# A change to a kernel

A Trainium2 kernel in raw Bass. Each change is traced through the code before it is run; then its result is given, and at the end why.

## The inputs

From the reference program:

~~~python
D_MODEL = 1024
BATCH = 1
SEQ = 256
DEPTH = 2
POOL_WINDOWS = (2, 4, 8, 16)
POOL_GROUP = 128
POOL_WIDTH = POOL_GROUP * len(POOL_WINDOWS)
ATTN_HEADS = 8
HEAD_DIM = 64
ATTN_WIDTH = ATTN_HEADS * HEAD_DIM
MOBA_BLOCK = 256
MOBA_TOPK = 3
Q_CHUNK = 64
RNN_BLOCKS = 10
RNN_BLOCK = 128
RNN_WIDTH = RNN_BLOCKS * RNN_BLOCK
RNN_CONV = 4
RG_C = 8.0
D_FF = 2816
FFN_CONV = 3
EPS = 1e-6
NEG_INF = -1e30
N_EVEN = (DEPTH + 1) // 2
N_ODD = DEPTH // 2
DEPTH_2 = 1
N_BRANCH = 4
D_MIX = D_MODEL // N_BRANCH
HEAD_A = 64
H_A = D_MIX // HEAD_A
LORA_W = 32
LORA_A = 32
LORA_V = 32
LORA_G = 64
LNX_EPS = 64e-5
CHUNK = 128
GROUP_B = 64
G_B = D_MIX // GROUP_B
CONV_K = 3
GROUP_D = 16
G_D = D_MIX // GROUP_D
N_STATE = 64
D_FF_2 = 4 * D_MODEL
LN_EPS = 1e-5
A_COLS = 3 * D_MIX + LORA_W + LORA_A + LORA_G
B_COLS = 2 * D_MIX
C_COLS = 3 * D_MIX
D_COLS = D_MIX
GATE_COLS = N_BRANCH * D_MODEL
OFF_B = A_COLS
OFF_C = OFF_B + B_COLS
OFF_D = OFF_C + C_COLS
OFF_G = OFF_D + D_COLS
def setup_inputs(seed=0):
    out = dict(first_inputs(seed))
    for name, value in second_inputs(seed + 1).items():
        if name != "x":
            out[name + "_2"] = value
    return out
def setup_inputs(seed=0):
    import zlib
    import numpy as np
    out = dict(_drawn_inputs(seed))
    spreads = {}
    factors = {'pa_q_gain': 5.107,
     'pa_k_gain': 5.546,
     'rg_conv_b': 2.992,
     'rg_b_a': 64.0,
     'rg_b_x': 47.717,
     'ffn_conv_b': 5.204,
     'rwkv_w2_2': 8.0,
     'rwkv_a0_2': 8.0,
     'rwkv_a2_2': 4.32,
     'rwkv_kk_2': 26.56,
     'rwkv_ka_2': 6.289,
     'rwkv_rk_2': 3.112,
     'rwkv_lnx_w_2': 8.0,
     'rwkv_lnx_b_2': 64.0,
     'sg_ln_w_2': 8.0,
     'sg_ln_b_2': 64.0,
     'sg_bs_2': 7.443,
     's5_a_re_2': 64.0,
     's5_a_im_2': 64.0,
     's5_b_re_2': 64.0,
     's5_b_im_2': 64.0,
     's5_c_re_2': 64.0,
     's5_c_im_2': 64.0,
     's5_log_dt_2': 64.0}
    for name, (base, spread) in spreads.items():
        noise = np.random.default_rng([zlib.crc32(name.encode()), seed]).standard_normal(out[name].shape)
        drawn = base * np.exp(spread * noise) if base else spread * noise
        out[name] = __import__('jax').numpy.asarray(drawn.astype(out[name].dtype))
    for name, factor in factors.items():
        out[name] = (out[name] * factor).astype(out[name].dtype)
    return out
~~~

## The kernel

This version passes the check below. Parts that the changes do not touch are left out, as marked.

~~~python
from contextlib import ExitStack
import concourse.bass as bass
import numpy as np
from concourse import mybir
F32 = mybir.dt.float32
F32R = mybir.dt.float32r
ALU = mybir.AluOpType
ACT = mybir.ActivationFunctionType
AX = mybir.AxisListType.X
MUL, ADD, SUB, MAX, MIN = ALU.mult, ALU.add, ALU.subtract, ALU.max, ALU.min
T = 256
TWO_PI = 6.283185307179586
# ... lines 13 to 35 left out
def const_arrays():
# ... lines 37 to 43 left out
    lo = np.where(k[:, :128] <= q, k[:, :128] - q, -1e34)
    hi = np.where(k <= q + 128, k - (q + 128), -1e34)
# ... lines 46 to 61 left out
    st = np.zeros((128, 4, 8))
# ... lines 63 to 100 left out
    for at in ATTN:
# ... lines 102 to 121 left out
    for at in PLAN:
# ... lines 123 to 143 left out
NR, NS, AHEAD = 9, 7, 5
# ... lines 145 to 148 left out
        self.sem, self.n, self.at = sem, 0, {}
    def up(self, key, by=1):
        self.n += by
        self.at[key] = self.n
        return self.sem, by
    def alias(self, key):
        self.at[key] = self.n
    def wait_ge(self, e, key=None):
        if not Signal.dry:
            v, k = self.n if key is None else self.at[key], (id(e), id(self))
            if Signal.passed.get(k, 0) < v:
                Signal.passed[k] = v
                e.wait_ge(self.sem, v)
class Blank:
    def then_inc(self, *_):
        return self
# ... lines 165 to 168 left out
def build(nc, d, out):
    with ExitStack() as ctx:
        cnt = [0]
        def alloc(stack, name, shape, dt=F32):
            cnt[0] += 1
            return stack.enter_context(nc.sbuf_tensor(f"{name}_{cnt[0]}", shape, dt))
        def signal(name):
            return Signal(ctx.enter_context(nc.semaphore("s_" + name)))
        ps = [ctx.enter_context(nc.psum_tensor(f"ps{i}", [128, 512], F32)) for i in range(8)]
        cst = alloc(ctx, "cst", [128, NCONST])
        vec = alloc(ctx, "vec", [128, NVEC])
        x = alloc(ctx, "x", [128, 8, T])
        hh = alloc(ctx, "hh", [128, 8, T + 64], F32R)
        hl = alloc(ctx, "hl", [128, 8, T + 64], F32R)
        rw4 = alloc(ctx, "raw", [128, 4, T])
        raw = [rw4[:, i, :] for i in range(4)]
        alloc(ctx, "fill", [128, 56])
        whi = [alloc(ctx, f"whi{i}", [128, 8, 128], F32R) for i in range(NS)]
        st = ExitStack()
        ring = [alloc(st, f"ring{i}", [128, 8, 128]) for i in range(NR)]
        st.close()
        wlo = [alloc(ctx, f"wlo{i}", [128, 8, 128], F32R) for i in range(NR)]
        rst = alloc(ctx, "rst", [128, T])
        sqa = alloc(ctx, "sqa", [128, T])
        sqt = alloc(ctx, "sqt", [128, 3, T])
        shw = alloc(ctx, "shw", [128, 3])
        dmy = alloc(ctx, "dmy", [128, 1])
        cosT = alloc(ctx, "cosT", [128, 8, T])
        sinT = alloc(ctx, "sinT", [128, 8, T])
        s5p = alloc(ctx, "s5p", [128, 20, 8])
        mod = alloc(ctx, "mod", [128, 48])
        gsc = alloc(ctx, "gsc", [128, 2, 8])
        cf = alloc(ctx, "cf", [128, 8, 10])
        sc32 = alloc(ctx, "sc32", [128, 8, 32])
        mrow = alloc(ctx, "mrow", [128, 512])
        st = ExitStack()
        u = alloc(st, "u", [128, 4, 16 + T])
        qk = alloc(st, "qk", [128, 8, T])
        sq = alloc(st, "sq", [128, 4, T])
        vf = alloc(st, "vf", [128, 4, T])
        vt = alloc(st, "vt", [128, 2, 512])
        alloc(st, "fill", [128, 48])
        pah = alloc(st, "pah", [128, 8, T], F32R)
        pal = alloc(st, "pal", [128, 8, T], F32R)
        ta = alloc(st, "ta", [128, 16 + T])
        tb = alloc(st, "tb", [128, 16 + T])
        pw = alloc(st, "pw", [128, 4, 128])
        gq = alloc(st, "gq", [128, 1])
        cst2 = alloc(st, "cst2", [128, 1408])
        L = alloc(st, "L", [128, 8, 384])
        PT = alloc(st, "PT", [128, 8, 384])
        sm = alloc(st, "sm", [128, 8, 8])
        tk = alloc(st, "tk", [128, 3, 4])
        iv = alloc(st, "iv", [128, 2, 16])
        ivk = alloc(st, "ivk", [128, 2, 2, 128])
# ... lines 224 to 231 stand in the diff
        pw_ = [alloc(st, "w", [128, 4, T])] * 2
        ptmp = [alloc(st, "tmp", [128, T])] * 2
        st.close()
        st = ExitStack()
        gate = alloc(st, "gate", [128, 10, T])
        xr = alloc(st, "xr", [128, 10, T])
        rr = alloc(st, "rr", [128, 10, T])
        ii = alloc(st, "ii", [128, 10, T])
        alloc(st, "fill", [128, 56])
        yh = alloc(st, "yh", [128, 10, T], F32R)
        yl = alloc(st, "yl", [128, 10, T], F32R)
        wab = alloc(st, "wab", [128, 20, 128])
        xl = alloc(st, "xl", [128, 3, T])
        sc = alloc(st, "sc", [128, 4, T])
# ... lines 246 to 253 stand in the diff
        pw_[1] = alloc(st, "w", [128, 4, T])
        ptmp[1] = alloc(st, "tmp", [128, T])
        st.close()
        st = ExitStack()
# ... lines 258 to 262 left out
        lo_ = alloc(st, "lo", [128, T])
        omu, mid, en = (alloc(st, n, [128, 8]) for n in ("omu", "mid", "en"))
        s2 = ExitStack()
        KT, VT = (alloc(s2, n, [128, 2, 256]) for n in ("KT", "VT"))
        N, NR_, MK = (alloc(s2, n, [128, 2, 4, 128]) for n in ("N", "NR", "MK"))
        bp = alloc(s2, "bp", [128, 2, 2, 8, 64])
        cp = alloc(s2, "cp", [128, 2, 8, 128])
        z5 = alloc(s2, "z", [128, 2, 2, T])
        s2.close()
        s2 = ExitStack()
        cb, cc_ = (alloc(s2, "c" + n, [128, 2, T]) for n in "bc")
        gu = alloc(s2, "gu", [128, 2, T])
        gv = alloc(s2, "gv", [128, 2, T])
        me = alloc(s2, "me", [128, 2, T])
        ws = alloc(s2, "ws", [128, 4, 128])
        bs_ = alloc(s2, "bs", [128, 4, 128])
        gvT = alloc(s2, "gvT", [128, 2, 256])
        alloc(s2, "fill", [128, 16])
        mgh = alloc(s2, "mgh", [128, 8, T], F32R)
        mgl = alloc(s2, "mgl", [128, 8, T], F32R)
        bd = alloc(s2, "bd", [128, 2, 2, 64])
        cd = alloc(s2, "cd", [128, 2, 8, 16])
        cc = alloc(s2, "cc", [128, 2, 8, 16])
        s2.close()
# ... lines 287 to 294 stand in the diff
              sqt[:, 0:2, :].rearrange("p a t -> p (a t)").rearrange("p (h t) -> p h t", h=4)]
        def v4(a):
# ... lines 297 to 309 left out
        def C(name, lo=0, hi=None):
            n = dict(CONSTS)[name]
            return cst[:, COFF[name] + lo:COFF[name] + (n if hi is None else hi)]
# ... lines 313 to 320 left out
        number, turn = {}, {}
        for n, (w, m, k, nk) in enumerate(order):
# ... lines 323 to 326 left out
        def chunks(w, m, nk):
            got, k = [], 0
            for n in split8(nk):
                got.append((number[w, m, k], k, n))
                k += n
            return got
        def tail(w, m, nk=8):
            return chunks(w, m, nk)[-1][0]
        gslot, turns, before, held = {}, 0, {}, [None] * 3
# ... lines 336 to 348 left out
        high, low, through = signal("high"), signal("low"), signal("through")
        square, sum_v, sum_g, stat = signal("square"), signal("sum_dve"), signal("sum_pool"), signal("stat")
        mean, root, scaled, hhigh, hlow = (signal(n) for n in ("mean", "root", "scaled", "hhigh", "hlow"))
        modded, resid, plain, shifted = signal("modded"), signal("resid"), signal("plain"), signal("shifted")
        ada_pe, ada_act, ada_dve = signal("ada_pe"), signal("ada_act"), signal("ada_dve")
        par_act, par_dve = signal("s5par_act"), signal("s5par_dve")
        at_pe, at_act, at_dve, at_pool = signal("attn_pe"), signal("attn_act"), signal("attn_dve"), signal("attn_pool")
        ff_act, ff_dve = signal("ffn_act"), signal("ffn_dve")
        rg_pe, rg_act, rg_dve, rg_pool = signal("rg_pe"), signal("rg_act"), signal("rg_dve"), signal("rg_pool")
        mx_act, mx_dve = signal("mix_act"), signal("mix_dve")
# ... lines 359 to 363 left out
        where = {}
# ... lines 365 to 370 left out
        def first(n):
            return chunks(*EARLY[n][0], 8)[0][0]
        def qk_tile(c):
            j = c % 4
            return c - 4, j // 2, 2 * (j % 2) + (c > 7)
        def pair(a, b):
            return lambda k: (a[:, k, :], b[:, k, :])
        def tensor_program(e):
            freed = {}
            held = set()
            spin = [0]
            def mm(o, l, r, start=True, stop=True):
                return e.matmul(o, l, r, start=start, stop=stop)
            def take(key):
                while spin[0] % 8 in held:
                    spin[0] += 1
                b = spin[0] % 8
                spin[0] += 1
                if b in freed:
                    s, ev = freed.pop(b)
                    s.wait_ge(e, ev)
                held.add(b)
                where[key] = b
                return ps[b]
            def give(key, s, ev):
                b = where[key]
                held.discard(b)
                freed[b] = s, ev
            def linear(w, ms, of, nk, need, rows=range(8)):
                outs = [take((w, m))[:, 0:T] for m in ms]
                for parts in zip(*(chunks(w, m, nk) for m in ms)):
                    k, n = parts[0][1:]
                    for i, q in enumerate(rows[0:n]):
                        need(k + q)
                        rh, rl = of(k + q)
                        for (c, _, _), o in zip(parts, outs):
                            low.wait_ge(e, c if c or q > 3 else "half")
                            j = turn[c] % NS
                            mm(o, whi[j][:, q, :], rh, k + i == 0, False)
                            mm(o, whi[j][:, q, :], rl, False, False)
# ... lines 411 to 416 stand in the diff
                c = width(n)
                outs = [take(at)[:, 0:c] for at in EARLY[n]]
                for k in range(8):
                    hlow.wait_ge(e, (n, k))
                    for (w, m), o in zip(EARLY[n], outs):
                        at = tail(w, m)
                        low.wait_ge(e, at)
                        j = turn[at] % NS
                        mm(o, whi[j][:, k, :], hh[:, k, 0:c], k == 0, False)
                        mm(o, whi[j][:, k, :], hl[:, k, 0:c], False, False)
                        t = mm(o, wlo[at % NR][:, k, :], hh[:, k, 0:c], False, k == 7)
                        if k == 7:
                            t.then_inc(*through.up(at))
                    if k < 7:
                        t.then_inc(*plain.up((n, k)))
                    if k == 1:
                        stats(n)
            def stats(n):
                p = take(("stat", n))
                (sum_g if n else sum_v).wait_ge(e, (n, 6))
                mm(p[:, 0:T], ones, sqa[:, :], True, False)
                square.wait_ge(e, (n, 7))
                mm(p[:, 0:T], ones, sqt[:, 2, :], False).then_inc(*stat.up(n))
# ... lines 440 to 446 stand in the diff
                            also(m)
            ada = {"n": 0, "late": None}
            def mod_step():
# ... lines 450 to 452 left out
                if k == 0:
                    take(("ada", r))
                p = ps[where["ada", r]]
                for z in range(2):
                    c = number["ada_w", n, z]
                    landed[c % NR].wait_ge(e, c)
                    ada_dve.wait_ge(e, "sc32")
                    for y in range(2):
                        g = 2 * z + y
                        t = mm(p[32 * g:32 * g + 32, :], sc32[:, k, :], ring[c % NR][:, 4 * y:4 * y + 4, :], k == 0, k == 7)
                    t.then_inc(*through.up(c))
# ... lines 464 to 466 left out
            def mod_turn():
                r, ada["late"] = ada["late"], None
                if r is not None:
                    p = take(("mod", r))
                    ada_act.wait_ge(e, r)
                    for q in range(4):
                        t = e.transpose(p[:, q * 128:q * 128 + 128], mrow[:, q * 128:q * 128 + 128], ident)
                    t.then_inc(*ada_pe.up(r))
                    give(("mod", r), ada_dve, ("mod", r))
            def pool_attn():
                def column(c):
                    linear("pa_w_in", [c], pair(hh[:, :, 0:T], hl[:, :, 0:T]), 8, lambda k: hlow.wait_ge(e, (0, k)))
                    if c < 4:
                        give(("pa_w_in", c), at_dve, ("u", c))
                    elif c < 12:
                        give(("pa_w_in", c), at_act, ("qk", c - 4))
                    else:
                        give(("pa_w_in", c), at_act, ("v", c - 12))
                    if c == 8:
                        row_stats()
                def row_stats():
                    p = take(("stat", 0))
# ... lines 489 to 548 left out
                def values_of(j):
                    p = take(("o", j))
# ... lines 551 to 558 left out
                    give(("o", j), at_dve, ("pal", 4 + j))
# ... lines 560 to 562 left out
                        column(at)
                    else:
                        part[at[0]](*at[1:])
                def also(m):
                    if m == 2:
                        mod_turn()
                residual(1, "pa_w_out", 8, pair(pah, pal), lambda k: at_dve.wait_ge(e, ("pal", k)), also, (4, 5, 6, 3, 2, 7, 1, 0))
            def conv_ffn(l):
                w = f"ffn_w_in{l}"
                n = 2 * l + 1
                early(n)
                for i, at in enumerate(EARLY[n]):
                    give(at, ff_dve, (l, "lift", i))
                project(w, [23, 2], n)
                give((w, 23), ff_dve, (l, "g", 1))
                give((w, 2), ff_dve, (l, "u", 2))
                for m in range(2, 22):
                    if m > 2:
                        project(w, [m], n)
                        give((w, m), ff_dve, (l, "u", m))
                    project(w, [m + 22], n)
                    give((w, m + 22), ff_dve, (l, "g", m))
                    if m in ADA_IN[l]:
                        mod_step()
                    if m == 4:
# ... lines 588 to 594 stand in the diff
                    wab_in.wait_ge(e, "all")
                    rg_dve.wait_ge(e, ("x", m))
                    mm(p[:, 0:T], wab[:, m, :], xr[:, m, :])
# ... lines 598 to 619 left out
                outs = [take(("rg_w_out", m)) for m in range(8)]
                at = [(k, m) for k in range(8) for m in range(8)] + [(k, m) for m in range(8) for k in (8, 9)]
                for k, m in at:
                    c = number["rg_w_out", 0, k]
                    j = turn[c] % NS
                    low.wait_ge(e, c)
                    rg_dve.wait_ge(e, ("yl", k))
                    o, a, z = outs[m][:, 0:T], whi[j][:, m, :], wlo[c % NR][:, m, :]
                    mm(o, a, yh[:, k, :], k == 0, False)
                    mm(o, a, yl[:, k, :], False, False)
                    t = mm(o, z, yh[:, k, :], False, k == 9)
                    if k == 9:
                        t.then_inc(*rg_pe.up(("out", m)))
                        give(("rg_w_out", m), resid, (3, m))
                    elif m == 7:
                        t.then_inc(*through.up(c))
            def y_of(m, n):
                c = number["yw", m, YW[n][0]]
                p = take(("yw", m, n))
                landed[c % NR].wait_ge(e, c)
                {0: rw_dve, 1: sg_dve, 2: sv_dve, 3: s5_act}[n].wait_ge(e, "y")
                for v in range(YW[n][1] // 2):
                    for k in range(2):
                        t = mm(p[:, v * T:v * T + T], ring[c % NR][:, 2 * v + k, :], yin[:, 2 * n + k, :], k == 0, k == 1)
                t.then_inc(*through.up(c))
                give(("yw", m, n), mx_dve, ("prod", m, n))
            def mixers():
# ... lines 647 to 667 left out
                def sg():
# ... lines 669 to 687 left out
                    t.then_inc(*sg_pe.up("turn"))
                    give("sg_turn", sg_act, "turn")
                    yield
                    for j in range(2):
                        p = take(("sg_mix", j))
                        sg_act.wait_ge(e, "turn")
# ... lines 694 to 726 left out
                def rwkv():
# ... lines 728 to 808 left out
                    for c in range(4):
                        z, q0 = c // 2, 64 * (c % 2)
                        rows = slice(q0, q0 + 64)
# ... lines 812 to 856 left out
                    p = take("ln_var")
# ... lines 858 to 864 left out
                for at in PLAN:
# ... lines 866 to 868 left out
                        y_of(at[1], 0)
                    elif isinstance(at, tuple):
                        merge(*at)
                    else:
                        next(steps[at])
                residual(5, "w_o", 8, pair(mgh, mgl), lambda k: mx_dve.wait_ge(e, ("ml", k)))
            def relu_ffn():
                early(5)
                for m in range(3):
                    give(("ffn_w1", m), ff_dve, (2, "lift", m))
                for m in range(3, 32):
# ... lines 880 to 888 left out
            conv_ffn(0)
            rglru()
# ... lines 891 to 897 stand in the diff
                rg_pe.wait_ge(e, ("out", 7))
            else:
                through.wait_ge(e, c)
        def scalar_program(e):
# ... lines 902 to 905 left out
            def feed(c):
                while split[0] < min(c + AHEAD + 2, len(order)):
                    n = split[0]
                    split[0] += 1
                    if n in turn:
                        nk, j = order[n][3], turn[n]
                        landed[n % NR].wait_ge(e, n)
                        if j >= NS:
                            used(e, at_turn[j - NS])
                        if n == 0:
                            act(whi[0][:, 0:4, :], ring[0][:, 0:4, :], ACT.Copy).then_inc(*high.up("half"))
                            landed_late.wait_ge(e, "all")
                        k = 0 if n else 4
                        act(whi[j % NS][:, k:nk, :], ring[n % NR][:, k:nk, :], ACT.Copy).then_inc(*high.up(n))
            def out_of(w, m, nk=8):
                through.wait_ge(e, tail(w, m, nk))
                return ps[where[w, m]][:, 0:T]
# ... lines 923 to 938 left out
            def high_of_h(n, m):
                last_h = {1: ("pa_w_in", 0), 2: ("ffn_w_in0", 43), 3: ("rg_w_in", 9), 4: ("ffn_w_in1", 43), 5: ("w_in", 26)}
                if n and m == 0:
                    through.wait_ge(e, tail(*last_h[n]))
                    if n > 3:
                        ada_dve.wait_ge(e, "gsc")
                        sh = mod[:, 24 * (n - 4):24 * (n - 4) + 8].unsqueeze(2).to_broadcast([128, 8, 2])
                        act(hh[:, :, T:T + 2], sh, ACT.Copy).then_inc(*hhigh.up((n, "shift")))
                act(hh[:, m, 0:T], x[:, m, :], ACT.Copy, gain(n, m)).then_inc(*hhigh.up((n, m)))
            def h_tiles(n):
                stats(n)
                for k in range(8):
                    scaled.wait_ge(e, (n, k))
                    r = raw[k % 4][:, :]
                    if n > 3:
                        act(r, r, ACT.Identity, gsc[:, n - 4, k:k + 1], mod[:, 24 * (n - 4) + k:24 * (n - 4) + k + 1]).then_inc(*modded.up((n, k)))
# ... lines 955 to 957 left out
                    else:
                        through.wait_ge(e, tail(*EARLY[n][2]))
                    act(hh[:, k, 0:T], r, ACT.Copy).then_inc(*hhigh.up((n, "scaled", k)))
            def residual(n, w, nk, also=None):
                for ms in ([0, 1], [2], [3], [4], [5], [6], [7]) if nk == 8 else [[m] for m in range(8)]:
                    feed(tail(w, ms[-1], nk))
                    for m in ms:
                        resid.wait_ge(e, (n, m))
                        gather(n, m)
                        if also:
                            also(m)
                        if n < 6:
                            high_of_h(n, m)
                if n < 6:
                    feed(first(n))
            def mod_step():
# ... lines 974 to 978 left out
                if k == 7:
                    through.wait_ge(e, c)
# ... lines 981 to 1007 left out
            def pool_attn():
# ... lines 1009 to 1011 left out
                def column(c):
                    feed(tail("pa_w_in", c))
                    if 3 < c < 12:
# ... lines 1015 to 1017 left out
                        act(sq[:, a, :], out_of("pa_w_in", c), ACT.Square).then_inc(*at_act.up(("sq", c)))
                        at_dve.wait_ge(e, "gq")
                        act(qk[:, c - 4, :], out_of("pa_w_in", c), ACT.Copy, gq[:, :] if c < 8 else P("k_gain")).then_inc(*at_act.up(("qk", c - 4)))
                    elif c > 11:
                        act(vf[:, c - 12, :], out_of("pa_w_in", c), ACT.Copy).then_inc(*at_act.up(("v", c - 12)))
# ... lines 1023 to 1052 left out
                def pool_out(g):
                    at_pe.wait_ge(e, ("po", g))
                    act(pah[:, g, :], ps[where["po", g]][:, 0:T], ACT.Copy, P("pool_scale", g)).then_inc(*at_act.up(("pah", g)))
                def values_of(j):
                    at_pe.wait_ge(e, ("o", j))
                    act(pah[:, 4 + j, :], ps[where["o", j]][:, 0:T], ACT.Copy).then_inc(*at_act.up(("pah", 4 + j)))
# ... lines 1059 to 1065 left out
            def conv_ffn(l):
# ... lines 1067 to 1070 left out
                def last_tap(z, nm, m, src, slot):
                    if slot > 2:
                        ff_dve.wait_ge(e, (l, "lo", slot - 3))
                    act(z[:, slot % 3, :], src, ACT.Identity, P(f"ffn_cw{l}", 88 + m), P(f"ffn_cb{l}", m)).then_inc(*ff_act.up((l, nm, slot)))
                def behind(m):
                    if m >= 2:
                        k = m - 2
                        ff_dve.wait_ge(e, (l, "mul", k))
                        act(hidh[l][:, k, :], zg_[:, k % 3, :], ACT.Copy).then_inc(*ff_act.up((l, "hi", k)))
                    if 1 <= m <= 22:
                        k = m - 1
                        z = zg_[:, k % 3, :]
                        ff_dve.wait_ge(e, (l, "g", k))
                        act(z, z, ACT.Gelu_apprx_tanh).then_inc(*ff_act.up((l, "gelu", k)))
                for m in range(22):
                    if m < 2:
                        ff_dve.wait_ge(e, (l, "lift", 2 * m))
# ... lines 1088 to 1091 left out
                    if m == 0:
                        ff_dve.wait_ge(e, (l, "lift", 1))
# ... lines 1094 to 1102 left out
                def also(m):
# ... lines 1104 to 1108 left out
            def rglru():
# ... lines 1110 to 1112 left out
                def last_tap(m):
                    if m < 3:
                        rg_dve.wait_ge(e, ("lift", m))
                    act(xr[:, m, :], xl[:, m, :] if m < 3 else out_of("rg_w_in", m + 10), ACT.Identity, P("rg_cw", 30 + m), P("rg_cb", m)).then_inc(*rg_act.up(("x", m)))
# ... lines 1117 to 1140 left out
                def high_of_y(m):
                    rg_dve.wait_ge(e, ("y", m))
                    act(yh[:, m:m + 2, :], gate[:, m:m + 2, :], ACT.Copy).then_inc(*rg_act.up(("yh", m)))
# ... lines 1144 to 1151 left out
                for m in range(10):
                    feed(tail("rg_w_in", m))
                    if m < 5:
                        act(gate[:, m, :], out_of("rg_w_in", m), ACT.Copy).then_inc(*rg_act.up(("gate", m)))
# ... lines 1156 to 1171 left out
                for k in range(10):
                    if k < 2:
                        high_of_y(2 * k + 6)
                    if k == 9:
                        for m in range(8):
                            resid.wait_ge(e, (3, m))
# ... lines 1178 to 1181 left out
            def mixers():
# ... lines 1183 to 1189 left out
                def column(m):
                    feed(tail("w_in", m))
                    if m < 7:
                        o = lo_[:, :] if m == 6 else (fr, fk, fv)[m // 2][:, m % 2, :]
                        rw_dve.wait_ge(e, ("lift", m) if m in lifted else "omu")
                        act(o, lifted[m] if m in lifted else out_of("w_in", m), ACT.Copy, omu[:, m:m + 1]).then_inc(*rw_act.up(("mix", m)))
                    elif m < 11:
                        act((gu, gv)[(m - 7) // 2][:, (m - 7) % 2, :], out_of("w_in", m), ACT.Gelu_apprx_tanh).then_inc(*sg_act.up(("in", m - 7)))
                    elif m < 15:
                        act((cb, cc_)[(m - 11) // 2][:, (m - 11) % 2, :], out_of("w_in", m), ACT.Copy).then_inc(*sv_act.up(("in", m - 11)))
# ... lines 1200 to 1203 left out
                    else:
                        act(yd[:, m - 17, :], out_of("w_in", m), ACT.Copy).then_inc(*s5_act.up(("u", m - 17)))
                def merge(m, n):
                    c = 19 + 8 * n + m
                    feed(tail("w_in", c))
                    if n == 0:
                        s5_dve.wait_ge(e, ("turned back", m))
                        act(ga[:, m, :], out_of("w_in", c), ACT.Sigmoid).then_inc(*mx_act.up(("gate", m, 0)))
# ... lines 1212 to 1214 left out
                    if free:
                        mx_dve.wait_ge(e, free)
                    act(gt[i], out_of("w_in", c), ACT.Sigmoid).then_inc(*mx_act.up(("gate", m, n)))
                    c = number["yw", m, YW[n][0]]
                    feed(c)
                    if n == 3:
                        if free2:
                            mx_dve.wait_ge(e, free2)
                        through.wait_ge(e, c)
                        act(gt[j], ps[where["yw", m, n]][:, T:2 * T], ACT.Sigmoid).then_inc(*mx_act.up(("glu", m)))
                def gather_branches(m):
                    feed(number["yw", m, 0])
                    mx_dve.wait_ge(e, ("merged", m))
                    act(mgh[:, m, :], ga[:, m, :], ACT.Copy).then_inc(*mx_act.up(("mh", m)))
                def sg():
# ... lines 1230 to 1233 left out
                    sg_pe.wait_ge(e, "turn")
                    act(gvT[:, :, :], ps[where["sg_turn"]][:, :].rearrange("p (z c) -> p z c", z=2), ACT.Copy).then_inc(*sg_act.up("turn"))
# ... lines 1236 to 1244 left out
                def rwkv():
# ... lines 1246 to 1288 left out
                    for c in range(4):
                        z, q0 = c // 2, 64 * (c % 2)
                        rows = slice(q0, q0 + 64)
                        yield
                        rw_pe.wait_ge(e, ("SA", c))
                        act(SA[rows, z, :], ps[where["SA", c]][rows, 0:256], ACT.Copy).then_inc(*rw_act.up(("SA", c)))
# ... lines 1295 to 1317 left out
            def relu_ffn():
                stat.wait_ge(e, 5)
                h_tiles(5)
                def high_of(m):
                    ff_act.wait_ge(e, (2, "sq", m))
                    act(hid2h[:, m, :], zz[:, m % 4, :], ACT.Copy).then_inc(*ff_act.up((2, "hi", m)))
                for m in range(32):
                    feed(tail("ffn_w1", m))
                    r = zz[:, m % 4, :]
                    if m < 3:
                        ff_dve.wait_ge(e, (2, "lift", m))
                        act(r, r, ACT.Relu, bias=shw[:, m:m + 1]).then_inc(*ff_act.up((2, "relu", m)))
                    else:
                        if m > 3:
                            ff_dve.wait_ge(e, (2, "lo", m - 4))
                        act(r, out_of("ffn_w1", m), ACT.Relu).then_inc(*ff_act.up((2, "relu", m)))
# ... lines 1334 to 1367 left out
        def vector_program(e):
            split = [0]
            ada = {"n": 0, "late": None}
            def tt(o, a, b, op):
                return e.tensor_tensor(o, a, b, op)
            def ts(o, a, s1, s2, op0, op1=None):
                return e.tensor_scalar(o, a, s1, None, op0) if s2 is None else e.tensor_scalar(o, a, s1, s2, op0, op1)
            def stt(o, a, s, b, op0, op1):
                return e.scalar_tensor_tensor(out=o, in0=a, scalar=s, in1=b, op0=op0, op1=op1)
            def low_of(lo, src, hi):
                return tt(lo, src, hi.bitcast(F32), SUB)
            def feed(c):
                while split[0] < min(c + AHEAD + 1, len(order)):
                    n = split[0]
                    split[0] += 1
                    if n in turn:
                        nk, j = order[n][3], n % NR
                        if n == 0:
                            high.wait_ge(e, "half")
                            low_of(wlo[0][:, 0:4, :], ring[0][:, 0:4, :], whi[0][:, 0:4, :]).then_inc(*low.up("half"))
                        k = 0 if n else 4
                        high.wait_ge(e, n)
                        low_of(wlo[j][:, k:nk, :], ring[j][:, k:nk, :], whi[turn[n] % NS][:, k:nk, :]).then_inc(*low.up(n))
            def out_of(w, m, nk=8):
                through.wait_ge(e, tail(w, m, nk))
                return ps[where[w, m]][:, 0:T]
# ... lines 1394 to 1398 left out
            def low_of_h(n, m):
                if n > 3 and m == 0:
                    sh = mod[:, 24 * (n - 4):24 * (n - 4) + 8].unsqueeze(2).to_broadcast([128, 8, 2])
                    hhigh.wait_ge(e, (n, "shift"))
                    low_of(hl[:, :, T:T + 2], sh, hh[:, :, T:T + 2]).then_inc(*hlow.up((n, "shift")))
                hhigh.wait_ge(e, (n, m))
                stt(hl[:, m, 0:T], x[:, m, :], gain(n, m), hh[:, m, 0:T].bitcast(F32), MUL, SUB).then_inc(*hlow.up((n, m)))
            def h_tiles(n):
                stats(n)
                mean.wait_ge(e, ("rst", n))
                for k in range(10):
                    if k < 8:
                        r = raw[k % 4][:, :]
                        if k > 3:
                            hlow.wait_ge(e, (n, "scaled", k - 4))
                        if n < 4:
                            stt(r, x[:, k, :], gain(n, k), rst[:, :], MUL, MUL).then_inc(*scaled.up((n, k)))
                        else:
                            tt(r, x[:, k, :], rst[:, :], MUL).then_inc(*scaled.up((n, k)))
                    if k >= 2:
                        q = k - 2
                        hhigh.wait_ge(e, (n, "scaled", q))
                        low_of(hl[:, q, 0:T], raw[q % 4][:, :], hh[:, q, 0:T]).then_inc(*hlow.up((n, "scaled", q)))
            def lift(o, n, i):
                w, m = EARLY[n][i]
                p = out_of(w, m)
# ... lines 1425 to 1431 stand in the diff
                    g = 16 if n == 5 else 40
                    stt(x[:, m, :], p, mod[:, g + m:g + m + 1], x[:, m, :], MUL, ADD).then_inc(*resid.up((n, m)))
            def add_squares(n, m):
                square.wait_ge(e, (n, m))
                sum_v.wait_ge(e)
                tt(sqa[:, :], sqa[:, :], sqt[:, m % 2, :], ADD).then_inc(*sum_v.up((n, m)))
            def residual(n, w, nk, also=None):
# ... lines 1439 to 1445 stand in the diff
                            low_of_h(n, m - 1)
                if n < 6:
                    low_of_h(n, 7)
                    feed(first(n))
# ... lines 1450 to 1455 left out
            def mod_turn():
                r, ada["late"] = ada["late"], None
                if r is not None:
                    o = mod[:, 16 * r:16 * r + 16].rearrange("p (g q) -> p g q", q=4)
                    a_ = P("ada_b", 16 * r, 16).rearrange("p (g q) -> p g q", q=4)
                    ada_pe.wait_ge(e, r)
                    i_ = ps[where["mod", r]][:, :].rearrange("p (q g s) -> p g q s", g=4, s=32)[:, :, :, 0]
                    tt(o, i_, a_, ADD).then_inc(*ada_dve.up(("mod", r)))
# ... lines 1464 to 1468 left out
            def s5_params():
# ... lines 1470 to 1484 left out
                for v in (c1, c2, TWO_PI - c1 - c2):
                    par_dve.wait_ge(e)
                    stt(c[6], c[7], -v, c[6], MUL, ADD).then_inc(*par_dve.up(("off", v)))
# ... lines 1488 to 1530 left out
                for n in range(8):
# ... lines 1532 to 1539 left out
                    stt(a, C("iota"), c[14][:, n:n + 1], a, MUL, ADD).then_inc(*par_dve.up(("a", n)))
# ... lines 1541 to 1548 left out
            def pool_attn():
                ts(gq[:, :], P("q_gain"), 0.125, None, MUL).then_inc(*at_dve.up("gq"))
                def column(c):
                    feed(tail("pa_w_in", c))
                    if c < 4:
                        mean.wait_ge(e, ("rst", 0))
                        tt(u[:, c, 16:], out_of("pa_w_in", c), rst[:, :], MUL).then_inc(*at_dve.up(("u", c)))
# ... lines 1556 to 1568 left out
                def sums(g):
# ... lines 1570 to 1576 left out
                    if g == 0:
# ... lines 1578 to 1580 left out
                        e.tensor_copy(sc32[:, :, :], cpar[15].unsqueeze(2).to_broadcast([128, 8, 32])).then_inc(*ada_dve.up("sc32"))
# ... lines 1582 to 1587 left out
                def scores(hd):
# ... lines 1589 to 1594 left out
                    stt(L[:, hd, 128:384], p[:, 128:384], iv[:, g, 8 + a:9 + a], dms[hd][:, 128:384], MUL, ADD).then_inc(*at_dve.up(("L", hd)))
# ... lines 1596 to 1605 left out
                def pool_out(g):
                    at_act.wait_ge(e, ("pah", g))
                    stt(pal[:, g, :], ps[where["po", g]][:, 0:T], P("pool_scale", g), pah[:, g, :].bitcast(F32), MUL, SUB).then_inc(*at_dve.up(("pal", g)))
                def values_of(j):
                    at_act.wait_ge(e, ("pah", 4 + j))
                    low_of(pal[:, 4 + j, :], ps[where["o", j]][:, 0:T], pah[:, 4 + j, :]).then_inc(*at_dve.up(("pal", 4 + j)))
# ... lines 1612 to 1617 left out
                def also(m):
# ... lines 1619 to 1622 left out
            def decay():
# ... lines 1624 to 1648 left out
                stt(c[3], c[3], 2.0, c[0], MUL, ADD).then_inc(*rg_dve.up("c3"))
# ... lines 1650 to 1653 left out
            def conv_ffn(l):
# ... lines 1655 to 1658 left out
                for i in range(3):
                    lift(zl[l][:, i, :], 2 * l + 1, i).then_inc(*ff_dve.up((l, "lift", i)))
                def taps(z, nm, m, src, slot):
                    ff_act.wait_ge(e, (l, nm, slot))
                    stt(z[:, slot % 3, 1:], src[:, 0:T - 1], P(f"ffn_cw{l}", 44 + m), z[:, slot % 3, 1:], MUL, ADD).then_inc(*ff_dve.up((l, nm, "mid", slot)))
                    ff_dve.wait_ge(e)
                    stt(z[:, slot % 3, 2:], src[:, 0:T - 2], P(f"ffn_cw{l}", m), z[:, slot % 3, 2:], MUL, ADD).then_inc(*ff_dve.up((l, nm, slot)))
                def behind(m):
                    if m >= 2:
                        k = m - 2
                        ff_act.wait_ge(e, (l, "hi", k))
                        low_of(hidl[l][:, k, :], zg_[:, k % 3, :], hidh[l][:, k, :]).then_inc(*ff_dve.up((l, "lo", k)))
                    if 1 <= m <= 22:
# ... lines 1672 to 1674 left out
                        tt(z, z, zu_[:, k % 3, :], MUL).then_inc(*ff_dve.up((l, "mul", k)))
# ... lines 1676 to 1689 left out
                def also(m):
# ... lines 1691 to 1694 left out
                    if l == 1 and m == 0:
                        for n, nm in enumerate(("norm_mix2", "norm_ffn2")):
                            ada_dve.wait_ge(e)
                            stt(gsc[:, n, :], mod[:, 24 * n + 8:24 * n + 16], 1.0, P(nm, 0, 8), ADD, MUL).then_inc(*ada_dve.up("gsc"))
# ... lines 1699 to 1780 left out
            def mixers():
# ... lines 1782 to 1873 left out
                def s5():
# ... lines 1875 to 1904 left out
                    for i in range(8):
                        p = ps[where["s5", i]][:, 0:512].rearrange("p (c t) -> p c t", c=2)
                        mg = s5p[:, 2, i:i + 1].to_broadcast([128, T])
# ... lines 1908 to 1933 left out
                def rwkv():
# ... lines 1935 to 2013 left out
                    for c in range(4):
                        z, q0 = c // 2, 64 * (c % 2)
                        rows = slice(q0, q0 + 64)
# ... lines 2017 to 2208 left out
    o["pa_w_in"] = tiles(a["pa_w_in"][0])
    o["pool_w"] = a["pa_pool_w"][0].transpose(1, 0, 2)
    o["pa_w_out"] = tiles(a["pa_w_out"][0])
# ... lines 2212 to 2216 left out
        o[f"ffn_w_out{l}"] = tiles(a["ffn_w_out"][l])
# ... lines 2218 to 2229 left out
    o["w_o"] = tiles(a["w_o_2"][0])
    o["ffn_w1"] = tiles(a["ffn_w1_2"][0])
    o["ffn_w2"] = tiles(a["ffn_w2_2"][0])
# ... lines 2233 to 2244 left out
~~~

## The check

Each version is built for the chip and then run in the instruction-level simulator with its race detector on. The run must end, and the outputs must be finite and agree with the reference within bounds. A version can fail by a data race, a semaphore race, a deadlock, NaN or inf, wrong values, a read of memory that it has not written, or a refusal by the build. The simulator fills memory that was never written with NaN and refuses most reads of bytes that still belong to an earlier tile. The race detector takes semaphore waits and drains, with what follows from them, as order. Queue order serves between TensorE's matmuls and transposes, except in the row-tile case below; on another engine it does not order a compute instruction's write after an earlier compute instruction's read, whatever the distance. It also counts as data races, when nothing orders them, two engines on one PSUM bank and 32-partition quadrant, reads included; two matmuls from different row tiles of one tiling mode into one bank and quadrant; and two Pool instructions in which different Q7 cores both read or both write the same 16 partitions, the cores being counted from each operand's start partition. A wait on an engine's compute instruction covers its earlier compute instructions. Most reads of SBUF or PSUM bytes last written under another tensor's name are refused, padding included.

## Change 1, to the kernel above

~~~diff
--- before.py
+++ after.py
@@ -224,8 +224,7 @@
         st.close()
         st = ExitStack()
         alloc(st, "fill", [128, 8])
-        hidh = [alloc(st, "hidh", [128, 22, T], F32R)] * 2
-        hidl = [alloc(st, "hidl", [128, 22, T], F32R)] * 2
+        hid = [alloc(st, "hid", [128, 2, 22, T], F32R)] * 2
         zu = [alloc(st, "zu", [128, 3, T])] * 2
         zg = [alloc(st, "zg", [128, 3, T])] * 2
         zl = [alloc(st, "zl", [128, 3, T])] * 2
@@ -246,8 +245,8 @@
         st.close()
         st = ExitStack()
         alloc(st, "fill", [128, 16])
-        hidh[1] = alloc(st, "hidh", [128, 22, T], F32R)
-        hidl[1] = alloc(st, "hidl", [128, 22, T], F32R)
+        hid[1] = alloc(st, "hid", [128, 2, 22, T], F32R)
+        hidh, hidl = [a[:, 0, :, :] for a in hid], [a[:, 1, :, :] for a in hid]
         zu[1] = alloc(st, "zu", [128, 3, T])
         zg[1] = alloc(st, "zg", [128, 3, T])
         zl[1] = alloc(st, "zl", [128, 3, T])
@@ -287,8 +286,8 @@
         st.close()
         st = ExitStack()
         alloc(st, "fill", [128, 48])
-        hid2h = alloc(st, "hidh2", [128, 32, T], F32R)
-        hid2l = alloc(st, "hidl2", [128, 32, T], F32R)
+        hid2 = alloc(st, "hid2", [128, 2, 32, T], F32R)
+        hid2h, hid2l = hid2[:, 0, :, :], hid2[:, 1, :, :]
         zz = alloc(st, "zz", [128, 4, T])
         st.close()
         MR = [mrow[:, :].rearrange("p (h t) -> p h t", h=4),
@@ -411,6 +410,17 @@
                             t = mm(o, wlo[c % NR][:, q, :], rh, False, k + i == nk - 1)
                             if i == n - 1:
                                 t.then_inc(*through.up(c))
+            def long_linear(w, m, both, nk, need):
+                p = take((w, m))
+                wide = p[:, :].rearrange("p (a t) -> p a t", a=2)
+                for c, k, n in chunks(w, m, nk):
+                    low.wait_ge(e, c)
+                    j = turn[c] % NS
+                    for q in range(n):
+                        need(k + q)
+                        mm(wide, whi[j][:, q, :], both[:, :, k + q, :], k + q == 0, False)
+                        t = mm(p[:, 0:T], wlo[c % NR][:, q, :], both[:, 0, k + q, :], False, k + q == nk - 1)
+                    t.then_inc(*through.up(c))
             def project(w, ms, n):
                 linear(w, ms, lambda k: (hh[:, k, 0:T], hl[:, k, 0:T]), 8, lambda k: hlow.wait_ge(e, (n, "scaled", k)))
             def early(n):
@@ -440,7 +450,10 @@
                 give(("stat", n), mean, n)
             def residual(n, w, nk, of, need, also=None, rows=range(8)):
                 for ms in ([0, 1], [2], [3], [4], [5], [6], [7]) if nk == 8 else [[m] for m in range(8)]:
-                    linear(w, ms, of, nk, need, rows)
+                    if nk > 8:
+                        long_linear(w, ms[0], of, nk, need)
+                    else:
+                        linear(w, ms, of, nk, need, rows)
                     for m in ms:
                         give((w, m), resid, (n, m))
                         if also:
@@ -588,7 +601,7 @@
                         mod_turn()
                 def also(m):
                     mod_turn()
-                residual(2 * l + 2, f"ffn_w_out{l}", 22, pair(hidh[l], hidl[l]), lambda k: ff_dve.wait_ge(e, (l, "lo", k)), also)
+                residual(2 * l + 2, f"ffn_w_out{l}", 22, hid[l], lambda k: ff_dve.wait_ge(e, (l, "lo", k)), also)
             def rglru():
                 def ri(m):
                     p = take(("ri", m))
@@ -891,7 +904,7 @@
             conv_ffn(1)
             mixers()
             relu_ffn()
-            residual(6, "ffn_w2", 32, pair(hid2h, hid2l), lambda k: ff_dve.wait_ge(e, (2, "lo", k)))
+            residual(6, "ffn_w2", 32, hid2, lambda k: ff_dve.wait_ge(e, (2, "lo", k)))
             stats(6)
         def used(e, c):
             if order[c][0] == "rg_w_out" and order[c][2] == 9:
@@ -1425,7 +1438,13 @@
                 if n > 3:
                     e.tensor_copy(shw[:, i:i + 1], ps[where[w, m]][:, T:T + 1]).then_inc(*shifted.up((n, i)))
                 return tt(o, p, rst[:, :], MUL)
-            def add_to_x(n, m, p):
+            def add_to_x(n, m, p, corrections=None):
+                if corrections is not None:
+                    if n < 5:
+                        tt(x[:, m, :], corrections, x[:, m, :], ADD).then_inc(*resid.up((n, m, "corrections")))
+                    else:
+                        stt(x[:, m, :], corrections, mod[:, 40 + m:41 + m], x[:, m, :], MUL, ADD).then_inc(*resid.up((n, m, "corrections")))
+                    resid.wait_ge(e)
                 if n < 5:
                     tt(x[:, m, :], p, x[:, m, :], ADD).then_inc(*resid.up((n, m)))
                 else:
@@ -1439,7 +1458,7 @@
                 for ms in ([0, 1], [2], [3], [4], [5], [6], [7]) if nk == 8 else [[m] for m in range(8)]:
                     feed(tail(w, ms[-1], nk))
                     for m in ms:
-                        add_to_x(n, m, out_of(w, m, nk))
+                        add_to_x(n, m, out_of(w, m, nk), ps[where[w, m]][:, T:2 * T] if nk > 8 else None)
                         if also:
                             also(m)
                         if m and n < 6:
~~~

### Trace

1. The hunks in order.
   - Allocation, first stack: `hidh` and `hidl`, each [128, 22, T] F32R, become one `hid` [128, 2, 22, T].
   - Second stack: the same for `hid[1]`. `hidh` and `hidl` become lists of views.
   - Third stack: `hid2` [128, 2, 32, T], with views `hid2h` and `hid2l`.
   - New `long_linear` on TensorE: one PSUM bank, all 512 columns, waits `low` and `need`, increments `through`.
   - TensorE `residual`: takes `long_linear` when `nk > 8`.
   - Two callers: pass `hid[l]` and `hid2` in place of `pair(...)`.
   - VectorE `add_to_x`: an optional first add of `corrections`, a new `resid` increment, and a wait on it.
   - VectorE `residual`: passes `ps[...][:, T:2*T]` when `nk > 8`.

2. Space and views. The old pair took 2 × 22 × 256 × 4 = 45,056 bytes per partition, and `hid` takes the same; `hid2` takes 2 × 32 × 1024 = 65,536, as before. There is no growth. `hidh, hidl = [a[:, 0, :, :] for a in hid], ...` runs after `hid[1] = alloc(...)`, so index 0 is the first tensor and index 1 the second. A write such as `act(hidh[l][:, k, :], ...)` lands in `hid[l]` at half 0, row k, and `low_of(hidl[l][:, k, :], ...)` in half 1. Writes and TensorE reads now carry one tensor name, so no read meets bytes last written under another name. Closed.

3. Is the new moving operand legal? `both[:, :, k + q, :]` is [128, 2, 256]: dim 0 is the partitions, then a step of 22·256 = 5632 elements (8192 for `hid2`) with count 2, then unit step with count 256. Both steps stay inside the tensor's own row and below the 32768 that the Trainium skill, on SBUF, gives as too large for the step field. The count is 512, the moving maximum. For k + q = 21 the second half ends at element 5632 + 21·256 + 255 = 11263, the last of 11264. For `hid2` it ends at 8192 + 31·256 + 255 = 16383, the last of 16384. The dtype is F32R, as for the weights `whi` and `wlo`. Legal.

4. The output `wide` is `p[:, :]` viewed as [128, 2, 256], contiguous: 512 fp32, 2 KiB, exactly one bank. The bank comes from `take`, which holds it until `give`, so no other tile of the program shares it. Legal.

5. Do the accumulation flags work over two widths? At k + q = 0 the wide matmul has start=True: it clears the bank's bits and overwrites all 512 columns. The narrow matmul follows at once with start=False into columns 0:256, whose bits are set, so it adds. At k + q = 1 the wide matmul adds to both halves. In the middle, chunk 2 starts with k > 0, so start stays False. At the last trip (21 or 31) the narrow one has stop=True. Nothing clears the bits again.
   - Columns 0:256 collect Σ whi·hi + wlo·hi.
   - Columns 256:512 collect Σ whi·lo.
   
   Their sum is the three products that `linear` put into one region.

6. Columns 256:512 never see stop=True. Does that spoil the read? The Trainium skill's PSUM page says `last_mm` behaves as 0x0 with no observable effect, and that a synchronised read of a partial sum is allowed. The written bits and data are set for all 512 columns. That statement closes it for the chip.

7. Which waits cover the inputs? In `linear`, each q did `need(k + q)` and then `low.wait_ge(e, c ...)`. In `long_linear`, `low.wait_ge(e, c)` comes first per chunk and `need(k + q)` per row. The "half" case belongs only to c = 0; `rg_w_out` and other weights aside, these ffn weights are not first, since `pa_w_in` is used before them. `need` waits for `ff_dve` at (l, "lo", k). VectorE's `low_of` for that row follows `ff_act.wait_ge(e, (l, "hi", k))`, so the high half is covered by the same wait. The strided operand names row k of each half and no byte of another row, so a later ScalarE write to `hidh` row 21 during the k = 0 matmul shares no byte with it. The rows of `hid2` follow the same `need`, on (2, "lo", k); the `hid2l` writer is left out, but its bytes are the same view.

8. Could the swapped wait order deadlock? Between the two waits TensorE does not increment anything, so it is released by the same set of events in either order. Per chunk there is one `through.up(c)`, on the last narrow matmul, as in `linear`. Matmuls complete in program order, so that increment covers the wide matmuls before it and the last reads of `whi` and `wlo`. The weight slots therefore recycle as before. Closed.

9. VectorE reads. `add_to_x(n, m, out_of(w, m, nk), ps[where[w, m]][:, T:2 * T] ...)`: `out_of` emits `through.wait_ge(e, tail(...))` before either instruction. That tail is the last chunk, so both halves of the bank are finished. Each new instruction has one PSUM input (`corrections`) and one SBUF tensor (`x`); the `mod` column is a pointer scalar. The PSUM page's limit of one PSUM tensor input is kept, and all operands start at partition 0.

10. The read-modify-write of `x[:, m, :]` twice. The first instruction writes x and increments `resid`; `resid.wait_ge(e)` waits for `self.n`, which is that increment; only then does the second read x. The Vector page warns that queue order does not protect a same-engine read after write, and this wait supplies the order. The first write to x stands behind the same `through` wait that stood before the only write earlier, so earlier readers of x are ordered no less than before.

11. Do the doubled `resid` counts confuse waiters? `up` records `self.at[(n, m)]` on the second instruction, under a key distinct from (n, m, "corrections"). For n = 2, going from a base B:
    - m = 0 takes B+1 and B+2;
    - m = 1 takes B+3 and B+4;
    - m = 7 ends at B+16.
    
    ScalarE's `resid.wait_ge(e, (n, m))` and TensorE's `give((w, m), resid, (n, m))` look the value up by key, so they wait for the second add. The bank is thus not reissued while either half is being read, and ScalarE does not read a half-summed x. The printed increments come from VectorE; the n = 3 site is left out.

12. Scale factors. For n = 2 and 4, `n < 5` gives plain adds. For n = 6 both adds use `mod[:, 40 + m:41 + m]`, matching g = 40. For n = 5 and n = 1, nk = 8, so `corrections` is None and `linear` is used. Is n = 3 affected? `rglru` has its own loop on TensorE, writing only 0:T, and does not call this `residual`; its VectorE side is left out, and the default None keeps it as it was. Values agree up to rounding.

13. Weighing. Storage, flags, operand legality, waits and counters each closed. The riskiest new access is VectorE's read of `ps[...][:, T:2*T]` with the second update of x. It is closed by `through.wait_ge(e, tail(w, m, nk))` and `resid.wait_ge(e)`. What remains is how the builder accepts a three-dimensional matmul output and how the simulator takes a half without a stop flag, and nothing printed opposes either. The forecast is a pass.

Verdict before the run: it passes the check (chance of passing: 88 in 100).

### Result

The version passed the check. It also gave the right result on a Trainium2 chip.

## Why change 1 passed

A near version was refused by the build:

~~~text
AssertionError: Matmult output 0 (ps0): the access pattern [[512, 128], [0, 2], [1, 256]] ([step, count] pairs, steps in elements) names some elements more than once. No semaphore wait can go between two writes of one instruction, and bass does not define which of them stays (an accumulating DMA loses additions). Name each element once, or split the instruction into several, each waiting for the one before to complete.
  line 481, in column: linear("pa_w_in", [c], hx, 8, lambda k: hlow.wait_ge(e, (0, k)))
  line 411, in linear: t = three(o, whi[j][:, q, :], wlo[c % NR][:, q, :], both, k + i == 0, k + i == nk - 1)
  line 400, in three: return mm(twice_over(o), hi, both, False, stop)
[cut]
~~~

From that version to this one (the hunks that bear on the fault; 9 others are left out):

~~~diff
--- before.py
+++ after.py
@@ -373,6 +373,6 @@
             j = c % 4
             return c - 4, j // 2, 2 * (j % 2) + (c > 7)
-        def twice_over(o):
-            return o.unsqueeze(1).to_broadcast([128, 2, T])
+        def pair(a, b):
+            return lambda k: (a[:, k, :], b[:, k, :])
         def tensor_program(e):
             freed = {}
@@ -396,7 +396,4 @@
                 held.discard(b)
                 freed[b] = s, ev
-            def three(o, hi, lo, both, start, stop):
-                mm(o, lo, both[:, 0, :], start, False)
-                return mm(twice_over(o), hi, both, False, stop)
             def linear(w, ms, of, nk, need, rows=range(8)):
                 outs = [take((w, m))[:, 0:T] for m in ms]
@@ -405,13 +402,26 @@
                     for i, q in enumerate(rows[0:n]):
                         need(k + q)
-                        both = of[:, :, k + q, 0:T]
+                        rh, rl = of(k + q)
                         for (c, _, _), o in zip(parts, outs):
                             low.wait_ge(e, c if c or q > 3 else "half")
                             j = turn[c] % NS
-                            t = three(o, whi[j][:, q, :], wlo[c % NR][:, q, :], both, k + i == 0, k + i == nk - 1)
+                            mm(o, whi[j][:, q, :], rh, k + i == 0, False)
+                            mm(o, whi[j][:, q, :], rl, False, False)
+                            t = mm(o, wlo[c % NR][:, q, :], rh, False, k + i == nk - 1)
                             if i == n - 1:
                                 t.then_inc(*through.up(c))
+            def long_linear(w, m, both, nk, need):
+                p = take((w, m))
+                wide = p[:, :].rearrange("p (a t) -> p a t", a=2)
+                for c, k, n in chunks(w, m, nk):
+                    low.wait_ge(e, c)
+                    j = turn[c] % NS
+                    for q in range(n):
+                        need(k + q)
+                        mm(wide, whi[j][:, q, :], both[:, :, k + q, :], k + q == 0, False)
+                        t = mm(p[:, 0:T], wlo[c % NR][:, q, :], both[:, 0, k + q, :], False, k + q == nk - 1)
+                    t.then_inc(*through.up(c))
             def project(w, ms, n):
-                linear(w, ms, hx, 8, lambda k: hlow.wait_ge(e, (n, "scaled", k)))
+                linear(w, ms, lambda k: (hh[:, k, 0:T], hl[:, k, 0:T]), 8, lambda k: hlow.wait_ge(e, (n, "scaled", k)))
             def early(n):
                 c = width(n)
@@ -444,5 +451,8 @@
             def residual(n, w, nk, of, need, also=None, rows=range(8)):
                 for ms in ([0, 1], [2], [3], [4], [5], [6], [7]) if nk == 8 else [[m] for m in range(8)]:
-                    linear(w, ms, of, nk, need, rows)
+                    if nk > 8:
+                        long_linear(w, ms[0], of, nk, need)
+                    else:
+                        linear(w, ms, of, nk, need, rows)
                     for m in ms:
                         give((w, m), resid, (n, m))
@@ -1427,5 +1439,11 @@
                     e.tensor_copy(shw[:, i:i + 1], ps[where[w, m]][:, T:T + 1]).then_inc(*shifted.up((n, i)))
                 return tt(o, p, rst[:, :], MUL)
-            def add_to_x(n, m, p):
+            def add_to_x(n, m, p, corrections=None):
+                if corrections is not None:
+                    if n < 5:
+                        tt(x[:, m, :], corrections, x[:, m, :], ADD).then_inc(*resid.up((n, m, "corrections")))
+                    else:
+                        stt(x[:, m, :], corrections, mod[:, 40 + m:41 + m], x[:, m, :], MUL, ADD).then_inc(*resid.up((n, m, "corrections")))
+                    resid.wait_ge(e)
                 if n < 5:
                     tt(x[:, m, :], p, x[:, m, :], ADD).then_inc(*resid.up((n, m)))
@@ -1441,5 +1459,5 @@
                     feed(tail(w, ms[-1], nk))
                     for m in ms:
-                        add_to_x(n, m, out_of(w, m, nk))
+                        add_to_x(n, m, out_of(w, m, nk), ps[where[w, m]][:, T:2 * T] if nk > 8 else None)
                         if also:
                             also(m)
~~~

The riskiest place is the one matmul that streams the high and low halves of an activation together. The near version wrote both onto the same 256 columns: `twice_over(o)` gave `[[512, 128], [0, 2], [1, 256]]`, a step of 0 with count 2. The build refused it because the output names elements more than once; that rule comes from the message.

This version uses `wide = p[:, :].rearrange("p (a t) -> p a t", a=2)`, whose two halves are columns 0:256 and 256:512 of one bank, so every element is named once. 512 fp32 is exactly one 2 KiB bank, the skill's limit for a matmul output.

The sum that the overlapping write was to make is done on VectorE instead: `add_to_x` adds `corrections` to x, `resid.wait_ge(e)` orders the second update behind the first, and `out_of` has already waited on `through` for the last chunk. Only the first wide matmul carries start; the narrow `wlo` matmul adds onto columns whose bits it set. The product has the same three terms as `linear`. The `nk == 8` sites that go through `linear`, which the near version had moved to `three`, keep three separate matmuls, as the `rg_w_out` loop does.

The trace in hindsight. Step 4 decided it, with steps 5 and 10: 512 distinct columns, one start, and a wait between the two updates of x. The recounts hold: 45,056 and 65,536 bytes, last elements 11263 and 16383, and n = 2 ending at B+16. Step 12 leaned on the left-out VectorE side of n = 3, and step 7 on the left-out `hid2l` writer; the pass settles both for the simulator. Step 13's doubt about a three-dimensional output is settled by the build accepting it, the one about a half without stop by the run in the simulator, and the chip run gave the right result.

To carry over. When two matmuls are merged into one with a wider moving operand, check that the output access pattern names each PSUM element once and fits one bank, and that whoever reads the bank now adds the separate halves with a wait between dependent updates.
